# A change to a kernel

A Trainium2 kernel in raw Bass. Each change is traced through the code before it is run; then its result is given, and at the end why.

## The inputs

From the reference program:

~~~python
D_MODEL = 2048
BATCH = 1
SEQ = 256
DEPTH = 1
HEAD_DIM = 128
D_MIX = D_MODEL
POOL_WIDTH = D_MIX // 4
N_POOL_GROUPS = 4
POOL_GROUP_DIM = POOL_WIDTH // N_POOL_GROUPS
POOL_WINDOWS = (2, 4, 8, 16)
ATTN_WIDTH = D_MIX // 2
N_ATTN_HEADS = ATTN_WIDTH // HEAD_DIM
LRU_WIDTH = D_MIX - POOL_WIDTH - ATTN_WIDTH
N_LRU_BLOCKS = 4
LRU_BLOCK_DIM = LRU_WIDTH // N_LRU_BLOCKS
LRU_CONV_WIDTH = 4
LRU_C = 8.0
D_FF = ((8 * D_MODEL // 3 + 255) // 256) * 256
FFN_CONV_WIDTH = 3
Q_BLOCK = 128
N_IN = POOL_WIDTH + 3 * ATTN_WIDTH + N_ATTN_HEADS + 2 * LRU_WIDTH
EPS = 1e-6
DEPTH_2 = 2
CHUNK = 64
N_MEM = 256
N_BRANCH = 4
BRANCH_WIDTH = D_MODEL // 4
N_HEADS = BRANCH_WIDTH // HEAD_DIM
IDX_HEADS = 8
IDX_DIM = 64
TOPK_MAX = 256
ROPE_BASE = 10000.0
W = BRANCH_WIDTH
SPLIT_SIZES = (W, W, W, W, IDX_HEADS * IDX_DIM, IDX_DIM, IDX_HEADS,
               W, W, W, W,
               W, W, W, W,
               W, W,
               N_BRANCH * D_MODEL)
def setup_inputs(seed=0):
    out = dict(first_inputs(seed))
    for name, value in second_inputs(seed + 1).items():
        if name != "x":
            out[name + "_2"] = value
    return out
def setup_inputs(seed=0):
    import zlib
    import numpy as np
    out = dict(_drawn_inputs(seed))
    spreads = {}
    factors = {'lru_conv_b': 4.928,
     'lru_ba': 23.192,
     'lru_bi': 8.0,
     'ffn_conv_b': 7.256,
     'qk_norm_g_2': 8.0,
     'ret_norm_g_2': 5.935,
     'hgrn_norm_g_2': 5.833}
    for name, (base, spread) in spreads.items():
        noise = np.random.default_rng([zlib.crc32(name.encode()), seed]).standard_normal(out[name].shape)
        drawn = base * np.exp(spread * noise) if base else spread * noise
        out[name] = jnp.asarray(drawn.astype(out[name].dtype))
    for name, factor in factors.items():
        out[name] = (out[name] * factor).astype(out[name].dtype)
    return out
~~~

## The kernel

This version passes the check below. Parts that the changes do not touch are left out, as marked.

~~~python
import itertools
from contextlib import ExitStack
import numpy as np
import concourse.bass as bass
from concourse import mybir
F32 = mybir.dt.float32
F32R = mybir.dt.float32r
ALU = mybir.AluOpType
ACT = mybir.ActivationFunctionType
AX = mybir.AxisListType
P = 128
S = 256
TB = S // P
D = 2048
KD = D // P
NW = 512
NB = D // NW
KC = 2
GT = KD // KC
RING = 4
HD = 128
NH = 4
# ... lines 23 to 25 left out
PARTS = 2
AH = D // PARTS
ADA_RING = 5
ADA_SLOTS = (14, 15, 16, 17, 18, 4, 5, 6, 7)
LAYERS = 2
# ... lines 31 to 33 left out
IDX_DIM = 64
# ... lines 35 to 43 left out
SCALE = float(HD) ** -0.5
FRONT = ("mk0", "mv0", "mk1", "x", "y", "p", "q0", "k0", "v0", "q1", "k1", "v1", "o0", "o1", "o2", "o3", "mv1")
F_OUT = FRONT.index("o0")
# ... lines 47 to 56 left out
F_END = [max(t for t, (v, _) in enumerate(F_TILES) if v == u) + 1 for u in range(len(FRONT))]
# ... lines 58 to 69 left out
EARLY = PARTS * M_GATE1
# ... lines 71 to 83 left out
def layer_uses():
    uses, at, acts, dves = [], 0, 0, 0
# ... lines 86 to 137 left out
    def settle(self):
        self.eng.wait_ge(self.sem, self.base + self.count)
# ... lines 140 to 147 left out
def build(nc, t):
    with ExitStack() as ctx:
# ... lines 150 to 160 left out
        R = sb("R", [P, 19456])
        yr = nc.alloc_sbuf_tensor_at("y_parts", [P, 19456], F32R, offset=r_at)
        mk_T = sb("mk_T", [P, LAYERS, NH, S])
# ... lines 164 to 171 left out
        pm_all = ctx.enter_context(nc.psum_tensor("pm", [P, 4, NW], F32))
        pm = [pm_all[:, b, :] for b in range(4)]
        def view(kb, *dims):
            n = int(np.prod(dims))
            assert int(kb * 256) + n <= 19456
            v = R[:, int(kb * 256):int(kb * 256) + n]
            names = "abcd"[:len(dims)]
            if len(dims) == 1:
                return v
            return v.rearrange(f"p ({' '.join(names)}) -> p {' '.join(names)}",
                               **{k: d for k, d in zip(names[1:], dims[1:])})
# ... lines 183 to 188 left out
        def flat(v):
            names = "abcd"[:len(v.shape) - 1]
            return v.rearrange(f"p {' '.join(names)} -> p ({' '.join(names)})")
        def V(name):
            return vec[:, VEC[name][0]:VEC[name][1]]
# ... lines 194 to 197 left out
        ident, ones = C("ident"), C("ones")
# ... lines 199 to 222 left out
        def slot(i, *dims):
            return view(4 * i, *dims)
        mem_f = view(0, KD, S)
# ... lines 226 to 228 left out
        hf_1 = slot(8, KD, S)
        sq_1 = hf_1.rearrange("p k s -> p (k s)").rearrange("p (a d) -> p a d", a=TB)
        c_rows = slot(12, PARTS, AH)
        ada_at = [slot(i, AH) for i in ADA_SLOTS]
        Zx, Zy, Zp = slot(0, TB, NW), slot(2, TB, NW), slot(8, TB, NW)
        X_, Y_, GR, GI, A_, TH = [slot(i, 4, S) for i in (1, 3, 4, 5, 6, 7)]
# ... lines 235 to 238 left out
        QK1 = slot(8, 2, NH, S)
# ... lines 240 to 244 left out
        o_tmp = slot(10, TB, NW)
        mem_f1 = slot(4, KD, S)
        xn_2 = slot(8, TB, D)
        hf_2 = slot(4, KD, S)
        sq_2 = [slot(0, TB, NW), slot(3, TB, NW)]
        con1 = con[:, 2 * P:2 * P + NCON1]
# ... lines 251 to 257 stand in the diff
        w_f = small_w[:, 0:KD * 8].rearrange("p (k n) -> p k n", n=8)
        lru_w = small_w[:, KD * 8:KD * 8 + 2 * 4 * P].rearrange("p (g b n) -> p g b n", g=2, b=4)
        gate_b = view(0, D)
        F_acc = view(8, NB, TB, NW)
        fg_rows = view(24, D)
        sw_hi = view_r(52, KD, SMALL)
        sw_lo = view_r(57, KD, SMALL)
        smallT = view(62, S)
        g_tok = view(24, TB, NW)
        u_tok = view(28, TB, NW)
        g_cv = view(32, 4, S)
        a_f = view(36, 4, S)
# ... lines 270 to 273 left out
        junk = view(36, TB, D)
        U = view(0, 5, TB, NW)
        QK2 = view(20, 2, NH, S)
        PT2 = view(20, NH, TB, S)
        qiT = view(20, 4, S)
        kiT = view(24, S)
        score = view(28, TB, S)
        ki2 = view(30, TB, P)
        small_u = view(31, TB, SMALL)
        br_f = view(32, 4, S)
        m_tmp = view(32, TB, NW)
        rel = view(36, IDX_HEADS, TB, S)
        sg = view(36, NB, TB, NW)
        merged = view(52, TB, D)
# ... lines 288 to 291 left out
        rows_b = view(28, 2, TB, NW)
        rope_t = view(16, TB, NW)
        PT_b = view(28, NH, TB, S)
        T = [view(0, NH, S), view(16, NH, S), view(20, NH, S), view(24, NH, S)]
# ... lines 296 to 301 left out
        vec_in, con_in, late_in, cons1_in, x_in, mem1_in, band_in, fw_in, lw_in = map(
            sem, ("vec_in", "con_in", "late_in", "cons1_in", "x_in", "mem1_in", "band_in", "fw_in", "lw_in"))
# ... lines 304 to 308 left out
        evac_act, evac_dve = map(sem, ("evac_act", "evac_dve"))
        dve_step, act_step = map(sem, ("dve_step", "act_step"))
# ... lines 311 to 314 left out
        hT_hi_done, hm_ready, xr_ready = map(sem, ("hT_hi_done", "hm_ready", "xr_ready"))
# ... lines 316 to 325 left out
        zf_ps, zf_in, zf_out, F_ready, F_ps, F_sb, wf_hi_done, wf_ready = map(
            sem, ("zf_ps", "zf_in", "zf_out", "F_ready", "F_ps", "F_sb", "wf_hi_done", "wf_ready"))
        pool_ps, pool_sb = map(sem, ("pool_ps", "pool_sb"))
        lru_ps, lru_act, lru_dve = map(sem, ("lru_ps", "lru_act", "lru_dve"))
# ... lines 330 to 339 left out
        sw_hi_done, sw_ready, smallT_sb = map(sem, ("sw_hi_done", "sw_ready", "smallT_sb"))
        block = ctx.enter_context(nc.Block())
        END_A, END_B, END_C, END_M = range(1, 5)
        PER_END = 4
        A_FF, A_L, A_PER = 13, 13 + 2 * NFF, IN2 + 16
        V_OUT, V_FF, V_L, V_PER = 2, 2 + NB, 2 + NB + NB * NFF, 16 + NB
# ... lines 346 to 353 stand in the diff
        AT0, AT = 2, 2
        @block.sync
        def _(sp):
            def tile(g, index):
                sp.dma_start(raw[:, g % RING, :], t["w"][index]).then_inc(raw_in[g % RING], 16)
            for g in range(FT):
# ... lines 360 to 371 left out
                if g == 26:
                    sp.dma_start(b_f, t["b_f"]).then_inc(fw_in, 16)
                    sp.dma_start(small_w[:, 0:KD * 8 + 8 * P], t["front_w"]).then_inc(fw_in, 16)
                    sp.dma_start(con1, t["con1"]).then_inc(cons1_in, 16)
                    sp.dma_start(pool_w, t["pool_w"]).then_inc(cons1_in, 16)
# ... lines 377 to 395 left out
        def _(pool):
# ... lines 397 to 404 left out
            pool.wait_ge(lru_ps, 6)
# ... lines 406 to 414 left out
        def _(act):
            def split(group, tiles, first=False):
                for g in tiles:
# ... lines 418 to 420 left out
                    act.activation(w_hi[:, g % RING, :, :].rearrange("p c n -> p (c n)"), raw[:, g % RING, :],
                                   ACT.Copy).then_inc(hi_done, 1)
# ... lines 423 to 434 left out
            def head_std(occ, n):
                act.wait_ge(hss_done, occ + 1)
                act.activation(hrs[:, 0:n], hss[:, 0:n], ACT.Sqrt).then_inc(hstd_done, 1)
            def y_transposed(occ, dest, gain=None):
                for q in range(2):
                    act.wait_ge(y_T_ps, occ * 2 + q + 1)
                    for c in range(2):
                        k = 2 * q + c
                        i = act.activation(dest[:, k, :], pm[2 + q][:, c * S:(c + 1) * S], ACT.Copy,
                                           scale=1.0 if gain is None else gain[:, k:k + 1])
                    i.then_inc(y_T_sb, 1)
            def heads_T(value, banks, dest, scale=1.0):
                for i, b in enumerate(banks):
                    act.wait_ge(T_ps, value + i + 1)
                    act.activation(flat(dest[:, 2 * i:2 * i + 2, :]), pm[b][:, :], ACT.Copy,
                                   scale=scale).then_inc(T_sb, 1)
# ... lines 451 to 454 left out
            def refill(p, src):
                act.activation(flat(hT_hi[:, 2 * p:2 * p + 2, :]), flat(src), ACT.Copy).then_inc(hT_hi_done, 1)
            def refill_at(g):
                p = g - RING - 88
                if p in (0, 1):
                    act.wait_ge(pool_sb, 4)
# ... lines 461 to 464 left out
                if p in (4, 5):
                    act.wait_ge(lru_dve, 5)
# ... lines 467 to 475 left out
            def upto(t):
                nonlocal fed
                while fed < t:
                    g = fed
                    act.wait_ge(raw_in[g % RING], 16 * (g // RING + 1))
                    if g >= RING:
                        act.wait_ge(tile_used, g - RING + 1)
                    act.activation(w_hi[:, g % RING, :, :].rearrange("p c n -> p (c n)"), raw[:, g % RING, :],
                                   ACT.Copy).then_inc(hi_done, 1)
                    u = front_takes.get(g)
                    if u is not None:
                        act.wait_ge(tile_used, F_END[u])
                        act.activation(flat(front_dest[FRONT[u]]), flat(front_bank(u)), ACT.Copy
                                       ).then_inc(evac_act, 1)
                    refill_at(g)
                    fed += 1
            def rows_T(occ, q, dest, scaled):
                act.wait_ge(rowsT_ps, occ * GT + q + 1)
                for c in range(KC):
# ... lines 495 to 497 left out
                    if scaled:
                        i = act.activation(dest[:, k, :], src, ACT.Identity, bias=mod[:, n + 2:n + 3],
                                           scale=mod[:, n:n + 1])
# ... lines 501 to 503 left out
            def attn_at(t, occ, S_, PT):
                def exp(h):
                    act.wait_ge(max_done, occ * NH + h + 1)
                    for tb in range(TB):
                        i = act.activation(S_[:, h, tb, :], S_[:, h, tb, :], ACT.Exp,
                                           bias=nmax[:, 2 * h + tb:2 * h + tb + 1],
                                           accum_out=psum_of[:, 2 * h + tb:2 * h + tb + 1])
                    i.then_inc(exp_done, 1)
                def probs(h):
                    act.wait_ge(P_T_ps, occ * NH + h + 1)
                    act.activation(flat(PT[:, h, :, :]), pm[h][:, :], ACT.Copy).then_inc(P_T_sb, 1)
# ... lines 515 to 528 left out
            def broadcast(h, dest, bank):
                act.wait_ge(bc_ready, h + 1)
                at = (h % 2) * AH
                for n in range(2):
                    act.activation(dest[:, at + n * NW:at + (n + 1) * NW],
                                   pm[bank + n][:, :], ACT.Copy).then_inc(bc_done, 1)
            for p in range(4):
                act.wait_ge(mem_in[p], 16)
                act.activation(flat(hT_hi[:, 4 * p:4 * p + 4, :]), flat(mem_f[:, 4 * p:4 * p + 4, :]), ACT.Copy
# ... lines 538 to 546 left out
            act.activation(spl[:, 0:4], spl[:, 0:4], ACT.Ln, bias=1.0).then_inc(lam_out, 1)
# ... lines 548 to 550 left out
            for q in range(GT):
                upto(14 + q // 3)
                if q == 3:
                    head_std(0, 8)
                rows_T(0, q, hf_1, False)
            upto(19)
            heads_T(0, (1, 2), mk_T[:, 0, :, :], scale=V("mk_g")[:, 0:1])
            def refill_mixed(s):
                act.wait_ge(tile_used, 2 * GT + s + 1)
                act.wait_ge(mod_taken, s + 1)
                for c in range(2):
                    k = 2 * s + c
                    act.activation(hT_hi[:, k, :], hf_1[:, k, :], ACT.Identity, bias=mod[:, 4 * s + 2 + c:4 * s + 3 + c],
                                   scale=mod[:, 4 * s + c:4 * s + c + 1])
                for c in range(2):
                    k = 2 * s + c
                    i = act.activation(hf_1[:, k, :], hf_1[:, k, :], ACT.Identity,
# ... lines 568 to 593 stand in the diff
                for c in range(2):
                    b = 2 * q + c
# ... lines 596 to 621 stand in the diff
                    g = 2 * q + c
# ... lines 623 to 635 stand in the diff
            upto(83)
            broadcast(0, gate_1, 2)
            upto(88)
            y_transposed(0, y_b0)
            upto(90)
            heads_T(8, (0, 1), QK1[:, 0, :, :], scale=SCALE)
            upto(94)
            heads_T(10, (2, 3), QK1[:, 1, :, :])
            attn_at(98, 1, S1, PT1)
            upto(107)
            broadcast(1, gate_1, 2)
            upto(110)
            for q in range(2):
                act.wait_ge(y_T_ps, 2 + q + 1)
                refill(6 + q, pm[2 + q][:, :].rearrange("p (c s) -> p c s", c=2))
            def block_squares_1(n):
                act.wait_ge(xr_ready, n + 1)
# ... lines 653 to 659 stand in the diff
            act.activation(rstd, ssq, ACT.Sqrt).then_inc(std_done, 1)
            act.wait_ge(mod2_ready, 1)
            for q in range(GT):
                upto(135 + q // 2)
                rows_T(1, q, hf_2, True)
            upto(FT + RING)
            def ff_col(name, j, k, n, at=0):
                return vec[:, bass.ds(VEC[name][0] + (j * 4 + k) * n + at, 1)]
            def tap(j):
                for q in range(2):
                    act.wait_ge(ff_ps, j * 4 + q + 1)
                    for c in range(2):
                        k = 2 * q + c
                        i = act.activation(g_cv[:, k, :], pm[q][:, c * S:(c + 1) * S], ACT.Identity,
                                           bias=ff_col("ffn_b", j, k, 1), scale=ff_col("ffn_w", j, k, 3, 2))
# ... lines 675 to 714 left out
            def entry(l, n):
                act.wait_ge(xT_ps, l * NB + n + 1)
                gain = gain_0 if l == 0 else LV("norm_g")
                for c in range(4):
                    k = 4 * n + c
                    i = act.activation(hT_hi[:, k, :], pm[n % 2 * 2 + c // 2][:, c % 2 * S:(c % 2 + 1) * S], ACT.Copy,
                                       scale=gain[:, k:k + 1])
# ... lines 722 to 731 left out
            for l in range(LAYERS):
# ... lines 733 to 739 left out
                def take_use(use):
# ... lines 741 to 746 left out
                    else:
                        if use.n == 0 and use.branch == 0:
                            act.wait_ge(rel_used, (l + 1) * IDX_HEADS)
                        elif use.n == 0:
                            act.wait_ge(evac_dve, v0 + NB * use.branch)
# ... lines 752 to 755 left out
                def upto(t):
                    nonlocal fed
                    while fed < t:
                        split((tile0 + fed) // GT, (fed % GT,))
                        use = TAKES.get(fed)
                        fed += 1
                        if use is not None:
                            take_use(use)
                def attn_at(t, occ, S_, PT):
                    def exp(h):
                        act.wait_ge(max_done, occ * NH + h + 1)
                        for tb in range(TB):
                            i = act.activation(S_[:, h, tb, :], S_[:, h, tb, :], ACT.Exp,
                                               bias=nmax[:, 2 * h + tb:2 * h + tb + 1],
                                               accum_out=psum_of[:, 2 * h + tb:2 * h + tb + 1])
                        i.then_inc(exp_done, 1)
                    def probs(h):
                        act.wait_ge(P_T_ps, occ * NH + h + 1)
                        act.activation(flat(PT[:, h, :, :]), pm[h][:, :], ACT.Copy).then_inc(P_T_sb, 1)
# ... lines 775 to 796 left out
                act.activation(flat(sw_hi), small_w[:, :], ACT.Copy).then_inc(sw_hi_done, 1)
# ... lines 798 to 811 left out
                act.activation(smallT[0:SMALL, :], pm[0][0:SMALL, 0:S], ACT.Copy).then_inc(smallT_sb, 1)
# ... lines 813 to 815 left out
                for tb in range(TB):
                    i = act.activation(small_u[:, tb, :], pm[1][:, tb * SMALL:(tb + 1) * SMALL], ACT.Copy,
                                       scale=rs[:, tb:tb + 1])
                i.then_inc(small_sb, 1)
                upto(T_A + 20)
                for i in range(2):
                    act.wait_ge(idx_ps, l * 3 + i + 1)
                    act.activation(flat(qiT[:, 2 * i:2 * i + 2, :]), pm[i][:, :], ACT.Copy).then_inc(idx_sb, 1)
                act.wait_ge(idx_ps, l * 3 + 3)
                act.activation(kiT, pm[2][:, 0:S], ACT.Copy).then_inc(idx_sb, 1)
                for h in range(IDX_HEADS):
                    upto(T_A + 22 + h // 2)
                    act.wait_ge(rel_ps, l * IDX_HEADS + h + 1)
                    act.activation(flat(rel[:, h, :, :]), pm[h % 4][:, :], ACT.Relu,
                                   scale=float(IDX_DIM) ** -0.5).then_inc(rel_sb, 1)
# ... lines 831 to 853 left out
                for q in range(2):
                    act.wait_ge(T_ps, tb0 + 8 + q + 1)
                    act.activation(flat(T[1][:, 2 * q:2 * q + 2, :]), pm[q][:, :], ACT.Sigmoid).then_inc(T_sb, 1)
# ... lines 857 to 875 left out
                for n in range(NB):
# ... lines 877 to 880 left out
                    act.activation(flat(mT_hi[:, 4 * n:4 * n + 4, :]), flat(pm_all[:, n % 2 * 2:n % 2 * 2 + 2, :]),
                                   ACT.Copy).then_inc(mT_hi_done, 1)
# ... lines 883 to 890 left out
        def _(pe):
# ... lines 892 to 950 left out
            def broadcast(h, bank):
                first = (M_GATE1, M_GATE1 + 8, M_GATE2, M_GATE2 + 8)[h]
                pe.wait_ge(ada_used, PARTS * (first + 8))
# ... lines 954 to 958 left out
            def upto(t):
                nonlocal done
                while done < t:
                    u, j = F_TILES[done]
                    before = BEFORE[u]
                    if j == 0 and before is not None:
                        if FRONT[before].startswith("o"):
                            pe.wait_ge(evac_dve, V_OUT + before - F_OUT + 1)
                        else:
                            pe.wait_ge(evac_act, F_ACTS[before])
                    if j == 0 and FRONT[u] == "p":
                        pe.wait_ge(T_sb, 2)
                    if FRONT[u] == "mk0" and j % 2 == 0:
                        pe.wait_ge(hT_ready, P_MEM0 + j // 2 + 1)
                    if FRONT[u] in ("x", "o0", "mv1"):
                        pe.wait_ge(hT_ready, {"x": P_MIX, "o0": P_Y, "mv1": P_MEM1}[FRONT[u]] + j + 1)
                    pe.wait_ge(lo_done, done + 1)
                    for c in range(KC):
                        k = j * KC + c
                        for tb in range(TB):
                            i = passes(front_bank(u, tb), hT, k, tb, done % RING, c, k == 0, k == KD - 1)
                    i.then_inc(tile_used, 1)
                    done += 1
            def attn_at(t, occ, v, t_value, forget):
                upto(t)
                pe.wait_ge(T_sb, t_value)
                for h in range(NH):
                    for tb in range(TB):
                        out = pm[h][:, tb * S:(tb + 1) * S]
                        pe.matmul(out, QK1[:, 0, h, tb * P:(tb + 1) * P], QK1[:, 1, h, :], start=True, stop=False)
                        i = pe.matmul(out, ident[:, forget + h:forget + h + 1].to_broadcast([P, P]), F_row,
                                      start=False, stop=True)
                    i.then_inc(logit_ps, 1)
                for h in range(NH):
                    upto(t + 3 + h)
                    pe.wait_ge(exp_done, occ * NH + h + 1)
                    for sb_ in range(TB):
                        for tb in range(TB):
                            i = pe.transpose(pm[h][:, sb_ * S + tb * P:sb_ * S + (tb + 1) * P],
                                             S1[:, h, tb, sb_ * P:(sb_ + 1) * P], ident)
# ... lines 999 to 1019 left out
            pe.wait_ge(fw_in, 32)
            pe.wait_ge(T_sb, 4)
            pe.wait_ge(hT_ready, P_MIX + GT)
            pe.wait_ge(wf_ready, 1)
            for k in range(KD):
                out = pm[0][0:8, 0:S]
                pe.matmul(out, wf_hi[:, k, :], hT_hi[:, k, :], start=(k == 0), stop=False)
# ... lines 1027 to 1053 stand in the diff
                    g = 2 * q + c
                    for sb_ in range(TB):
# ... lines 1056 to 1075 stand in the diff
            attn_at(69, 0, Zv[0], 8, 0)
            upto(79)
            broadcast(0, 2)
            upto(84)
            pe.wait_ge(bc_done, 2)
            y_T(0, o1)
            upto(86)
# ... lines 1083 to 1107 left out
            def down(G, j, taken):
                pe.wait_ge(aT_ready, j + 1)
                for n in range(NB):
                    pe.wait_ge(evac_dve, V_FF + j * NB + n - 1)
                    pe.wait_ge(evac_act, taken - (1 if n == 0 else 0))
                    short(G, n, (aT_hi, aT_lo))
            pe.wait_ge(evac_dve, V_FF)
# ... lines 1115 to 1118 left out
            with pe.Fori(0, NFF - 2) as j:
                g0 = G_FF + 2 + j * 3
                pe.wait_ge(evac_act, A_FF + j * 2 + 1)
                pe.wait_ge(evac_dve, V_FF + j * NB - 1)
                group(g0, 0, hT)
                ff_T(j)
                pe.wait_ge(evac_dve, V_FF + j * NB)
# ... lines 1126 to 1130 left out
            pe.wait_ge(evac_dve, V_FF + j * NB - 1)
            group(g0, 0, hT)
            ff_T(j)
            pe.wait_ge(evac_dve, V_FF + j * NB)
# ... lines 1135 to 1138 left out
            for n in range(NB):
                pe.wait_ge(evac_dve, V_FF + j * NB + n - 1)
# ... lines 1141 to 1157 left out
            for n in range(NB):
                pe.wait_ge(evac_dve, V_FF + j * NB + n - 1)
                short(g0 + 3, n, (aT2_hi, aT2_lo), lambda i: entry(0, n - 2) if n >= 2 and i == 0 else None)
            for l in range(LAYERS):
# ... lines 1162 to 1168 left out
                def upto(t):
                    nonlocal done
                    while done < t:
                        u = USE_AT[done]
                        use = USES[u]
                        j = done - use.first
                        b = (l * len(USES) + u) % 2
                        if j == 0:
                            if u < 2:
                                pe.wait_ge(evac_dve, v0 - 1 + u)
                            elif USES[u - 2].kind in ("col", "gate"):
                                pe.wait_ge(evac_act, evac0 + USES[u - 2].acts)
                            else:
                                pe.wait_ge(evac_dve, v0 + USES[u - 2].dves)
                        if use.kind == "branch":
                            lhs = (yT_hi, yT_lo)
                            if j == 0 and use.n == 0:
                                pe.wait_ge(section, end + END_A + use.branch)
                        elif use.kind == "out":
                            lhs = (mT_hi, mT_lo)
                            if use.n == 0 and j % 2 == 0:
                                pe.wait_ge(mT_ready, l * NB + j // 2 + 1)
                        else:
                            lhs = hT
                            if u == 0 and j % 2 == 0:
                                pe.wait_ge(hk_ready, l * NB + j // 2 + 1)
                        pe.wait_ge(lo_done, tile0 + done + 1)
                        for c in range(KC):
                            k = j * KC + c
                            for tb in range(TB):
                                i = passes(pg[b][:, tb, :], lhs, k, tb, done % RING, c, k == 0,
                                           k == use.tiles * KC - 1)
                        i.then_inc(tile_used, 1)
                        done += 1
# ... lines 1203 to 1341 left out
        def _(dve):
            step = Steps(dve, dve_step)
            tt, stt, ts = dve.tensor_tensor, dve.scalar_tensor_tensor, dve.tensor_scalar
            def split(group, tiles):
                for g in tiles:
                    dve.wait_ge(hi_done, group * GT + g + 1)
                    tt(flat(w_lo[:, g % RING, :, :]), raw[:, g % RING, :],
                       flat(w_hi[:, g % RING, :, :]).bitcast(F32), ALU.subtract).then_inc(lo_done, 1)
# ... lines 1350 to 1354 left out
            def split_act(src, hi, lo, sem_):
                step(dve.tensor_copy(hi, src))
                step.settle()
                tt(lo, src, hi.bitcast(F32), ALU.subtract).then_inc(sem_, 1)
            def row_norm(occ, squares):
                dve.wait_ge(ssq_done, squares)
                ts(ssq, ssq, 1.0 / D, EPS, ALU.mult, ALU.add).then_inc(var_done, 1)
# ... lines 1362 to 1369 left out
            def head_std(occ, n):
                ts(hss[:, 0:n], hss[:, 0:n], 1.0 / HD, EPS, ALU.mult, ALU.add).then_inc(hss_done, 1)
                dve.wait_ge(hstd_done, occ + 1)
                step(dve.reciprocal(hrs[:, 0:n], hrs[:, 0:n]))
                step.settle()
# ... lines 1375 to 1388 left out
            dve.sem_inc(evac_dve, 2)
# ... lines 1390 to 1399 left out
            def gain_stage(s):
                dve.wait_ge(ada_used, 4 * PARTS * (s + 1))
                tt(mod[:, 4 * s:4 * s + 2], mod[:, 4 * s:4 * s + 2], V("g_mix")[:, 2 * s:2 * s + 2], ALU.mult
                   ).then_inc(mod_taken, 1)
# ... lines 1404 to 1408 left out
            L0, L1 = V("lb")[:, 0:4], V("lb")[:, 4:8]
            step(tt(t8[:, 0:4], L0, L1, ALU.max))
            step.settle()
            step(tt(t8[:, 4:8], L0, t8[:, 0:4], ALU.subtract))
            step(tt(t8[:, 8:12], L1, t8[:, 0:4], ALU.subtract))
            step.settle()
            step(ts(t8[:, 12:16], V("lam"), -1.0, None, ALU.mult))
            step.settle()
            tt(spl[:, 4:8], V("lam"), t8[:, 12:16], ALU.min).then_inc(lam_in, 1)
# ... lines 1418 to 1420 left out
            for i in range(PARTS * M_GATE2):
                late = i - EARLY
                weighs.setdefault(EARLY_FEEDS[i] if late < 0 else 44 + 87 * late // 96, []).append(i)
            outs_at = {F_END[F_OUT + n] - 1 + RING: n for n in range(NB)}
            def lower(base, p, src):
                dve.wait_ge(hT_hi_done, base + p + 1)
                k = 2 * p
                tt(flat(hT_lo[:, k:k + 2, :]), flat(src), flat(hT_hi[:, k:k + 2, :]).bitcast(F32), ALU.subtract
                   ).then_inc(hT_ready, 1)
            def refill_at(g):
                p = g - RING - 88
                if p in (0, 1):
                    lower(P_Y, p, y_pool[:, 2 * p:2 * p + 2, :])
                if p in (2, 3):
                    lower(P_Y, p, y_b0[:, 2 * p - 4:2 * p - 2, :])
                if p in (4, 5):
                    lower(P_Y, p, y_lru[:, 2 * p - 8:2 * p - 6, :])
                p = g - RING - 120
                if 0 <= p < GT:
                    lower(P_MEM1, p, mem_f1[:, 2 * p:2 * p + 2, :])
                for p in range(2 * (g - FT), 2 * (g - FT) + 2):
                    if 0 <= p < GT:
                        lower(P_FF, p, hf_2[:, 2 * p:2 * p + 2, :])
            def residual(n):
                dve.wait_ge(tile_used, F_END[F_OUT + n])
# ... lines 1446 to 1456 stand in the diff
                    g = fed
# ... lines 1458 to 1469 stand in the diff
                dve.wait_ge(evac_act, F_ACTS[FRONT.index(f"mk{l}")])
                head_squares(flat(mk_tok[l]), flat(mk_sq[l]), 0, 8)
                ts(hss[:, 0:8], hss[:, 0:8], 1.0 / HD, EPS, ALU.mult, ALU.add).then_inc(hss_done, 1)
            def mem_normed(l):
                dve.wait_ge(hstd_done, l + 1)
# ... lines 1475 to 1480 stand in the diff
                tt(flat(hT_lo[:, k:k + 4, :]), flat(src[:, k:k + 4, :]), flat(hT_hi[:, k:k + 4, :]).bitcast(F32),
                   ALU.subtract).then_inc(hT_ready, 1)
            def attn_at(t, occ, S_, mask, forget):
                for h in range(NH):
                    upto(t + h)
                    dve.wait_ge(logit_ps, occ * NH + h + 1)
                    for tb in range(TB):
                        step(stt(S_[:, h, tb, :], pm[h][:, tb * S:(tb + 1) * S],
                                 F_t[:, tb, forget + h:forget + h + 1], mask[:, tb, :], ALU.add, ALU.add))
# ... lines 1490 to 1502 left out
            step(dve.memset(F_row, 0.0))
            for tb in range(TB):
                i = ts(diag[:, tb, :], ident, rstd[:, tb:tb + 1], None, ALU.mult)
# ... lines 1506 to 1511 left out
            step(tt(spl[:, 0:4], spl[:, 0:4], t8[:, 12:16], ALU.add))
            step.settle()
            step(ts(spl[:, 0:4], spl[:, 0:4], -8.0, None, ALU.mult))
            step(tt(t8[:, 0:4], t8[:, 4:8], t8[:, 8:12], ALU.add))
# ... lines 1516 to 1520 left out
            step.settle()
            step(tt(lb[:, 0:4], t8[:, 4:8], t8[:, 4:8], ALU.subtract))
            step(tt(lb[:, 4:8], t8[:, 4:8], t8[:, 8:12], ALU.add))
            step.settle()
            step(tt(lb[:, 4:8], lb[:, 4:8], t8[:, 4:8], ALU.subtract))
            upto(14)
# ... lines 1527 to 1553 stand in the diff
            dve.tensor_tensor_scan(F_row[0:8, :], ones[0:8, 0:1].to_broadcast([8, S]), logf, 0.0, ALU.mult, ALU.subtract
                                   ).then_inc(F_ready, 1)
            upto(55)
            dve.wait_ge(lru_act, 2)
            for k in (2, 1, 0):
                d = 3 - k
                for b in range(4):
                    src = pm[2 + b // 2][:, (b % 2) * S:(b % 2 + 1) * S]
                    step(stt(X_[:, b, d:], src[:, 0:S - d], V("conv_w")[:, 4 * b + k:4 * b + k + 1],
                             X_[:, b, d:], ALU.mult, ALU.add))
                step.settle()
            dve.sem_inc(lru_dve, 1)
            upto(62)
            dve.wait_ge(lru_act, 5)
            for b in range(4):
                step(ts(GR[:, b, :], GR[:, b, :], spl[:, b:b + 1], None, ALU.mult))
            step.settle()
            dve.sem_inc(lru_dve, 1)
# ... lines 1572 to 1595 stand in the diff
            stt(flat(y_lru), flat(GR), 0.5, flat(X_), ALU.mult, ALU.mult).then_inc(lru_dve, 1)
            dve.wait_ge(F_sb, 1)
            dve.wait_ge(cons1_in, 16 * 2)
            attn_at(73, 0, S1, causal, 0)
            upto(82)
            attn_out(0, o1, final=y_ready)
# ... lines 1602 to 1605 left out
            for q in range(2):
                lower(P_Y, 6 + q, pm[2 + q][:, :].rearrange("p (c s) -> p c s", c=2))
            upto(131)
            dve.wait_ge(ada_used, PARTS * M_GATE2)
            scales = mod[:, M_FF:M_GATE2].rearrange("p (s c) -> p s c", c=4)[:, :, 0:2]
            tt(scales, scales, V("g_ffn").rearrange("p (s c) -> p s c", c=2), ALU.mult).then_inc(mod2_ready, 1)
            upto(132)
            dve.wait_ge(ssq_done, FRONT_SSQ)
            step(dve.tensor_reduce(ssq, ssq_n.rearrange("p (a n) -> p a n", a=TB), AX.X, ALU.add))
# ... lines 1615 to 1627 left out
            def conv(j):
# ... lines 1629 to 1636 left out
                dve.sem_inc(ff_conv, 1)
# ... lines 1638 to 1645 left out
            def down_out(G, j, n):
                dve.wait_ge(tile_used, G * GT + 2 * n + 2)
                F_ = F_acc[:, n, :, :]
                dve.wait_ge(evac_dve, V_FF + j * NB + n)
                tt(F_, F_, pg[n % 2][:, :, :], ALU.add).then_inc(evac_dve, 1)
# ... lines 1651 to 1706 left out
            def ff_out(n):
# ... lines 1708 to 1710 left out
                dve.wait_ge(evac_dve, V_FF + (NFF - 1) * NB + n + 1)
                step(tt(F_, F_, gate_b[:, n * NW:(n + 1) * NW].unsqueeze(1).to_broadcast([P, TB, NW]), ALU.mult))
                step.settle()
                xs = x[:, :, n * NW:(n + 1) * NW]
                tt(xs, xs, F_, ALU.add).then_inc(xb_ready, 1)
# ... lines 1716 to 1730 left out
            dve.sem_inc(waited, 1)
# ... lines 1732 to 1739 left out
            for l in range(LAYERS):
# ... lines 1741 to 1745 left out
                def merge(use):
# ... lines 1747 to 1752 left out
                    if use.branch == 0:
                        tt(m, pg[b][:, :, :], sg[:, n, :, :], ALU.mult).then_inc(evac_dve, 1)
                        return
                    tt(m_tmp, pg[b][:, :, :], sg[:, n, :, :], ALU.mult).then_inc(evac_dve, 1)
                    dve.wait_ge(evac_dve, v0 + use.dves)
# ... lines 1758 to 1763 left out
                def add_out(use):
                    b = (l * len(USES) + USES.index(use)) % 2
                    dve.wait_ge(tile_used, tile0 + use.end)
                    xs = x[:, :, use.n * NW:(use.n + 1) * NW]
                    tt(xs, xs, pg[b][:, :, :], ALU.add).then_inc(evac_dve, 1)
                    dve.wait_ge(evac_dve, v0 + use.dves)
                    dve.sem_inc(xb_ready, 1)
                def upto(t):
                    nonlocal fed
                    while fed < t:
                        split((tile0 + fed) // GT, (fed % GT,))
                        use = ENDS.get(fed - RING)
                        fed += 1
                        if use is not None and use.kind == "branch":
                            merge(use)
                        elif use is not None and use.kind == "out":
                            add_out(use)
# ... lines 1781 to 1797 left out
                def branch_out(n, o, z, t):
# ... lines 1799 to 1805 left out
                    tt(yT_lo, br_f, yT_hi.bitcast(F32), ALU.subtract).then_inc(section, 1)
# ... lines 1807 to 1815 left out
                tt(flat(sw_lo), small_w[:, :], flat(sw_hi).bitcast(F32), ALU.subtract).then_inc(sw_ready, 1)
# ... lines 1817 to 1819 left out
                if l == 0:
# ... lines 1821 to 1828 left out
                    dve.sem_inc(x_normed, 1)
# ... lines 1830 to 1832 left out
                else:
# ... lines 1834 to 1836 left out
                    ts(ssq, ssq, 1.0 / D, EPS, ALU.mult, ALU.add).then_inc(var_done, 1)
# ... lines 1838 to 1841 left out
                dve.sem_inc(rs_ready, 1)
# ... lines 1843 to 1874 left out
                for r in range(ROUNDS):
                    upto(T_A + 30 + 3 * r // 2)
                    dve.sem_inc(waited, 1)
# ... lines 1878 to 1880 left out
                    dve.sem_inc(waited, 1)
# ... lines 1882 to 1957 left out
                ts(flat(T[0]), flat(T[1]), -1.0, 1.0, ALU.mult, ALU.add).then_inc(K_ready, 1)
# ... lines 1959 to 2010 left out
                for n in range(NB):
                    upto(T_Y[3] + 8 + 2 * n)
                    dve.wait_ge(mT_hi_done, l * NB + n + 1)
                    tt(flat(mT_lo[:, 4 * n:4 * n + 4, :]), flat(pm_all[:, n % 2 * 2:n % 2 * 2 + 2, :]),
                       flat(mT_hi[:, 4 * n:4 * n + 4, :]).bitcast(F32), ALU.subtract).then_inc(mT_ready, 1)
# ... lines 2016 to 2058 left out
def kernel(**inputs):
# ... lines 2060 to 2083 left out
    for l in range(LAYERS):
        w2 = a["w_in_2"][l]
        sizes = (512, 512, 512, 512, 512, 72, 512, 512, 512, 512, 512, 512, 512, 512, 512, 512)
        at = np.concatenate([[0], np.cumsum(sizes)])
# ... lines 2088 to 2130 left out
~~~

## The check

Each version is built for the chip and then run in the instruction-level simulator with its race detector on. The run must end, and the outputs must be finite and agree with the reference within bounds. A version can fail by a data race, a semaphore race, a deadlock, NaN or inf, wrong values, a read of memory that it has not written, or a refusal by the build. The simulator fills memory that was never written with NaN and refuses most reads of bytes that still belong to an earlier tile.

## Change 1, to the kernel above

~~~diff
--- before.py
+++ after.py
@@ -251,7 +251,7 @@
         causal = con1[:, 0:TB * S].rearrange("p (a s) -> p a s", a=TB)
         pool_w = mv[:, 1, 0, :].rearrange("p (g d) -> p g d", g=4)
         F_row = mv[:, 1, 1, 0:S]
-        zf, logf = view(12, S)[0:8, :], view(13, S)[0:8, :]
+        zf, logf = view(16, S)[0:8, :], view(17, S)[0:8, :]
         wf_hi, wf_lo = view_r(5, KD, 8), view_r(5.5, KD, 8)
         F_t = sc[:, 240:256].rearrange("p (a h) -> p a h", a=TB)
         b_f = sc[0:8, 288:289]
@@ -346,8 +346,7 @@
         HN0, HN = 2, 4
         P_MEM0, P_MIX, P_Y, P_MEM1, P_FF = 0, 4, 12, 20, 28
         FRONT_SSQ = TB + TB * NB
-        EARLY_FEEDS = [2 + 41 * i // EARLY for i in range(EARLY)]
-        READY = [max(EARLY_FEEDS[4 * PARTS * (s + 1) - 1] + 1, 20 + s) for s in range(GT)]
+        EARLY_FEEDS = [2 + 38 * i // EARLY for i in range(EARLY)]
         def front_bank(u, tb=slice(None)):
             b = BANK[FRONT[u]]
             return pm_all[:, 2:4, :][:, tb, :] if b == 2 else pg[b][:, tb, :]
@@ -568,26 +567,27 @@
                                        bias=mod[:, 4 * s + 2 + c:4 * s + 3 + c],
                                        scale=mod[:, 4 * s + c:4 * s + c + 1])
                 i.then_inc(hT_hi_done, 1)
-            for s in range(GT):
-                if s == 5:
-                    upto(31)
-                    head_std(1, 8)
-                if s == 6:
-                    upto(35)
-                    act.wait_ge(fw_in, 32)
-                    act.activation(flat(wf_hi), flat(w_f), ACT.Copy).then_inc(wf_hi_done, 1)
-                    upto(37)
-                    heads_T(2, (0, 1), mk_T[:, 1, :, :], scale=V("mk_g")[:, 1:2])
-                upto(READY[s])
+            for s in range(5):
+                upto((23, 24, 25, 26, 29)[s])
                 refill_mixed(s)
-            upto(49)
+            upto(31)
+            head_std(1, 8)
+            upto(33)
+            refill_mixed(5)
+            upto(35)
+            act.wait_ge(fw_in, 32)
+            act.activation(flat(wf_hi), flat(w_f), ACT.Copy).then_inc(wf_hi_done, 1)
+            upto(37)
+            heads_T(2, (0, 1), mk_T[:, 1, :, :], scale=V("mk_g")[:, 1:2])
+            upto(38)
+            refill_mixed(6)
+            upto(43)
+            refill_mixed(7)
+            upto(52)
             act.wait_ge(zf_in, 1)
             act.activation(logf, logf, ACT.Exp).then_inc(zf_out, 1)
             act.wait_ge(zf_out, 1)
             act.activation(logf, logf, ACT.Ln, bias=1.0).then_inc(zf_out, 1)
-            upto(52)
-            act.wait_ge(F_ps, 1)
-            act.activation(flat(F_t), pm[0][:, 0:TB * 8], ACT.Copy, scale=-1.0).then_inc(F_sb, 1)
             upto(54)
             for q in range(2):
                 act.wait_ge(lru_ps, q + 1)
@@ -596,26 +596,28 @@
                     i = act.activation(X_[:, b, :], pm[2 + q][:, c * S:(c + 1) * S], ACT.Identity,
                                        bias=V("conv_b")[:, b:b + 1], scale=V("conv_w")[:, 4 * b + 3:4 * b + 4])
                 i.then_inc(lru_act, 1)
-            upto(56)
             for q in range(2):
                 act.wait_ge(lru_ps, q + 3)
                 act.activation(flat(Y_)[:, q * NW:(q + 1) * NW], pm[q][:, :], ACT.Copy).then_inc(lru_act, 1)
-            for gate, (dst, bias) in enumerate(((GR, "ba"), (GI, "bi"))):
-                upto(60 + gate)
-                act.wait_ge(lru_ps, gate + 5)
-                for b in range(4):
-                    i = act.activation(dst[:, b, :], pm[2 * gate + b // 2][:, (b % 2) * S:(b % 2 + 1) * S],
-                                       ACT.Sigmoid, bias=V(bias)[:, b:b + 1])
-                i.then_inc(lru_act, 1)
-            upto(63)
+            upto(59)
             for q in range(2):
                 act.wait_ge(pool_ps, q + 1)
                 act.activation(flat(pool_d[:, 2 * q:2 * q + 2, :]), pm[q][:, :],
                                ACT.Copy).then_inc(pool_sb, 1)
+            for gate, (dst, bias) in enumerate(((GR, "ba"), (GI, "bi"))):
+                upto(61 + gate)
+                act.wait_ge(lru_ps, gate + 5)
+                for b in range(4):
+                    i = act.activation(dst[:, b, :], pm[2 - 2 * gate + b // 2][:, (b % 2) * S:(b % 2 + 1) * S],
+                                       ACT.Sigmoid, bias=V(bias)[:, b:b + 1])
+                i.then_inc(lru_act, 1)
+            upto(65)
+            act.wait_ge(F_ps, 1)
+            act.activation(flat(F_t), pm[0][:, 0:TB * 8], ACT.Copy, scale=-1.0).then_inc(F_sb, 1)
             act.wait_ge(lru_dve, 2)
             act.activation(flat(A_), flat(GR), ACT.Exp).then_inc(lru_act, 1)
             act.activation(flat(TH), flat(GR), ACT.Tanh, scale=-1.0).then_inc(lru_act, 1)
-            upto(65)
+            upto(66)
             for q in range(2):
                 act.wait_ge(pool_ps, q + 3)
                 for c in range(2):
@@ -623,13 +625,12 @@
                     i = act.activation(y_pool[:, g, :], pm[2 + q][:, c * S:(c + 1) * S], ACT.Copy,
                                        scale=V("pool_scale")[:, g:g + 1])
                 i.then_inc(pool_sb, 1)
-            upto(67)
+            upto(69)
+            heads_T(4, (0, 1), QK1[:, 0, :, :], scale=SCALE)
             act.wait_ge(lru_dve, 3)
             act.activation(flat(TH), flat(TH), ACT.Sqrt).then_inc(lru_act, 1)
             act.wait_ge(lru_dve, 4)
             act.activation(flat(GR), flat(GR), ACT.Tanh, scale=0.7978845608028654).then_inc(lru_act, 1)
-            upto(68)
-            heads_T(4, (0, 1), QK1[:, 0, :, :], scale=SCALE)
             upto(70)
             heads_T(6, (2, 3), QK1[:, 1, :, :])
             attn_at(74, 0, S1, PT1)
@@ -653,7 +654,7 @@
                 for tb in range(TB):
                     act.activation(sq_2[n % 2][:, tb, :], x[:, tb, n * NW:(n + 1) * NW], ACT.Square,
                                    accum_out=ssq_n[:, tb * NB + n:tb * NB + n + 1]).then_inc(ssq_done, 1)
-            for n, at in enumerate((115, 117, 125, 132)):
+            for n, at in enumerate((116, 118, 126, 132)):
                 upto(at)
                 block_squares_1(n)
             act.wait_ge(var_done, 2)
@@ -1027,27 +1028,13 @@
                 pe.matmul(out, wf_lo[:, k, :], hT_hi[:, k, :], start=False, stop=False)
                 i = pe.matmul(out, wf_hi[:, k, :], hT_lo[:, k, :], start=False, stop=(k == KD - 1))
             i.then_inc(zf_ps, 1)
-            upto(50)
-            pe.wait_ge(F_ready, 1)
-            for tb in range(TB):
-                i = pe.transpose(pm[0][:, tb * 8:(tb + 1) * 8], F_row[0:8, tb * P:(tb + 1) * P], ident[0:8, 0:8])
-            i.then_inc(F_ps, 1)
-            upto(52)
+            upto(51)
             pe.wait_ge(evac_act, F_ACTS[FRONT.index("p")])
             transposes(Zx, (2, 3), lru_ps)
-            upto(54)
-            pe.wait_ge(F_sb, 1)
+            pe.wait_ge(zf_in, 1)
             transposes(Zy, (0, 1), lru_ps)
-            upto(58)
+            upto(55)
             pe.wait_ge(lru_act, 4)
-            pe.wait_ge(lru_dve, 1)
-            for gate in range(2):
-                for b in range(4):
-                    i = pe.matmul(pm[2 * gate + b // 2][:, (b % 2) * S:(b % 2 + 1) * S], lru_w[:, gate, b, :],
-                                  X_[:, b, :], start=True, stop=True)
-                i.then_inc(lru_ps, 1)
-            upto(61)
-            pe.wait_ge(lru_act, 5)
             pe.wait_ge(band_in, 16)
             for q in range(2):
                 for c in range(2):
@@ -1056,20 +1043,34 @@
                         i = pe.matmul(pm[q][:, c * S:(c + 1) * S], Zp[:, sb_, g * P:(g + 1) * P],
                                       band[:, sb_, g, :], start=(sb_ == 0), stop=(sb_ == 1))
                 i.then_inc(pool_ps, 1)
-            upto(63)
-            pe.wait_ge(lru_act, 6)
+            for gate in range(2):
+                upto(58 + gate)
+                if gate == 0:
+                    pe.wait_ge(lru_dve, 1)
+                else:
+                    pe.wait_ge(pool_sb, 2)
+                for b in range(4):
+                    i = pe.matmul(pm[2 - 2 * gate + b // 2][:, (b % 2) * S:(b % 2 + 1) * S], lru_w[:, gate, b, :],
+                                  X_[:, b, :], start=True, stop=True)
+                i.then_inc(lru_ps, 1)
+            upto(62)
+            pe.wait_ge(lru_act, 5)
+            pe.wait_ge(cons1_in, 16 * 2)
             for q in range(2):
-                pe.wait_ge(pool_sb, q + 1)
                 for c in range(2):
                     g = 2 * q + c
                     i = pe.matmul(pm[2 + q][:, c * S:(c + 1) * S], pool_w[:, g, :], pool_d[:, g, :],
                                   start=True, stop=True)
                 i.then_inc(pool_ps, 1)
-            upto(65)
-            pe.wait_ge(pool_sb, 2)
+            pe.wait_ge(lru_act, 6)
+            pe.wait_ge(F_ready, 1)
+            for tb in range(TB):
+                i = pe.transpose(pm[0][:, tb * 8:(tb + 1) * 8], F_row[0:8, tb * P:(tb + 1) * P], ident[0:8, 0:8])
+            i.then_inc(F_ps, 1)
+            upto(66)
+            pe.wait_ge(F_sb, 1)
             pe.wait_ge(evac_act, F_ACTS[FRONT.index("q0")])
             transposes(Zq[0], (0, 1), T_ps)
-            upto(66)
             pe.wait_ge(pool_sb, 4)
             pe.wait_ge(evac_act, F_ACTS[FRONT.index("k0")])
             transposes(Zk[0], (2, 3), T_ps)
@@ -1446,11 +1447,10 @@
                 dve.wait_ge(bc_done, 4)
                 xs = x[:, :, n * NW:(n + 1) * NW]
                 gb = gate_1[:, n * NW:(n + 1) * NW].unsqueeze(1).to_broadcast([P, TB, NW])
-                step(tt(o_tmp, front_bank(F_OUT + n), gb, ALU.mult))
-                step.settle()
-                tt(xs, xs, o_tmp, ALU.add).then_inc(evac_dve, 1)
+                tt(o_tmp, front_bank(F_OUT + n), gb, ALU.mult).then_inc(evac_dve, 1)
                 dve.wait_ge(evac_dve, V_OUT + n + 1)
-                dve.sem_inc(xr_ready, 1)
+                tt(xs, xs, o_tmp, ALU.add).then_inc(xr_ready, 1)
+                dve.wait_ge(xr_ready, n + 1)
             def upto(t):
                 nonlocal fed
                 while fed < t:
@@ -1458,12 +1458,12 @@
                     dve.wait_ge(hi_done, g + 1)
                     tt(flat(w_lo[:, g % RING, :, :]), raw[:, g % RING, :],
                        flat(w_hi[:, g % RING, :, :]).bitcast(F32), ALU.subtract).then_inc(lo_done, 1)
+                    if g in outs_at:
+                        residual(outs_at[g])
                     for i in weighs.get(g, ()):
                         if i == 0:
                             dve.wait_ge(c_ready, 1)
                         weigh(i)
-                    if g in outs_at:
-                        residual(outs_at[g])
                     refill_at(g)
                     fed += 1
             def mem_squares(l):
@@ -1475,6 +1475,8 @@
                 step(dve.reciprocal(hrs[:, 0:8], hrs[:, 0:8]))
                 step.settle()
                 by_head(flat(mk_tok[l]), flat(mk_tok[l]), hrs[:, 0:8], 8, hn_ready)
+            def mixed_low(s):
+                lower(P_MIX, s, hf_1[:, 2 * s:2 * s + 2, :])
             def lower_4(p, src):
                 dve.wait_ge(hT_hi_done, p + 1)
                 k = 4 * (p % 4)
@@ -1527,27 +1529,41 @@
             mem_squares(0)
             upto(15)
             mem_normed(0)
-            for s in range(GT):
-                if s == 5:
-                    upto(30)
-                    mem_squares(1)
-                    upto(32)
-                    mem_normed(1)
-                if s == 6:
-                    upto(36)
-                    dve.wait_ge(wf_hi_done, 1)
-                    tt(flat(wf_lo), flat(w_f), flat(wf_hi).bitcast(F32), ALU.subtract).then_inc(wf_ready, 1)
-                upto(READY[s])
+            for s in range(4):
+                upto(20 + s)
                 gain_stage(s)
-                upto(READY[s] + 1)
-                lower(P_MIX, s, hf_1[:, 2 * s:2 * s + 2, :])
-            upto(48)
+            for s in range(3):
+                upto(24 + s)
+                mixed_low(s)
+            gain_stage(4)
+            upto(27)
+            mixed_low(3)
+            upto(30)
+            mixed_low(4)
+            gain_stage(5)
+            mem_squares(1)
+            upto(32)
+            mem_normed(1)
+            upto(34)
+            mixed_low(5)
+            upto(35)
+            gain_stage(6)
+            upto(36)
+            dve.wait_ge(wf_hi_done, 1)
+            tt(flat(wf_lo), flat(w_f), flat(wf_hi).bitcast(F32), ALU.subtract).then_inc(wf_ready, 1)
+            upto(39)
+            mixed_low(6)
+            upto(40)
+            gain_stage(7)
+            upto(44)
+            mixed_low(7)
+            upto(51)
             dve.wait_ge(fw_in, 32)
             dve.wait_ge(zf_ps, 1)
             step(ts(zf, pm[0][0:8, 0:S], b_f, None, ALU.add))
             step.settle()
             stt(logf, zf, -1.0, zf, ALU.mult, ALU.min).then_inc(zf_in, 1)
-            upto(50)
+            upto(53)
             dve.wait_ge(zf_out, 2)
             step(stt(logf, zf, 0.0, logf, ALU.min, ALU.subtract))
             step.settle()
@@ -1572,24 +1588,24 @@
             upto(63)
             dve.wait_ge(lru_act, 6)
             step(tt(flat(GI), flat(GI), flat(X_), ALU.mult))
-            upto(65)
+            upto(66)
             dve.wait_ge(lru_act, 8)
             step(tt(flat(GR), flat(Y_), flat(Y_), ALU.mult))
             step.settle()
             step(ts(flat(GR), flat(GR), 0.044715, 1.0, ALU.mult, ALU.add))
             step(tt(flat(X_), flat(A_), flat(A_), ALU.mult))
             step.settle()
-            upto(66)
+            upto(67)
             stt(flat(TH), flat(X_), 1.0, flat(TH), ALU.add, ALU.mult).then_inc(lru_dve, 1)
             dve.wait_ge(lru_dve, 3)
             tt(flat(GR), flat(GR), flat(Y_), ALU.mult).then_inc(lru_dve, 1)
-            upto(68)
+            upto(69)
             dve.wait_ge(lru_act, 9)
             step(tt(flat(GI), flat(GI), flat(TH), ALU.mult))
             step.settle()
             for b in range(4):
                 step(dve.tensor_tensor_scan(X_[:, b, :], A_[:, b, :], GI[:, b, :], 0.0, ALU.mult, ALU.add))
-            upto(70)
+            upto(71)
             dve.wait_ge(lru_act, 10)
             step(stt(flat(GR), flat(GR), 1.0, flat(Y_), ALU.add, ALU.mult))
             step.settle()
~~~

### Trace

1. Hunks, in order.
- `zf, logf` move from `view(12)`, `view(13)` to `view(16)`, `view(17)`.
- `EARLY_FEEDS` factor goes from 41 to 38; `READY` goes.
- Act: the eight `refill_mixed` calls get fixed feeds; the `logf` activations go to 52.
- Act: the `F_t` copy goes from 52 to 65; `pool_d` copies come before the gates; gate banks become `2 - 2 * gate`; `heads_T(4)` comes before Sqrt.
- Act: `block_squares_1` feeds are 116, 118, 126, 132.
- PE: the order is now Zx, Zy, band matmuls, gates, `pool_w`, F transposes, Zq, Zk; banks `pm[0..3]`.
- DVE: `residual` increments `evac_dve` after the product and `xr_ready` on the add; it precedes `weigh` in a feed.
- DVE: `mixed_low` and `gain_stage` are scheduled by hand; later `upto` numbers move.

2. Does the new `zf`/`logf` place collide? `slot(i)` is `view(4 * i)`, so blocks 16 and 17 lie in slot 4, which is `GR` and also an `ADA_SLOTS` entry and the start of `mem_f1`. The old place was in `Y_` (slot 3). `GR` is first written by Act after `lru_ps` 5. PE gives that count after `pe.wait_ge(lru_dve, 1)`, and DVE's `sem_inc(lru_dve, 1)` follows the settled convolutions, which follow the scan that reads `logf`. The Trainium skill's PSUM page calls the VectorE queue strict FIFO, and the settle covers later instructions of that queue, so the scan has finished reading. Act's Exp and Ln precede the sigmoid on Act, and DVE consumed them through `zf_out` 2. The old `Y_` place needed the F wait before Zy; now Zy needs only `pm[0]` free, and `pe.wait_ge(zf_in, 1)` gives that, since `stt` follows the settled read of `pm[0]`.

3. Can an adaLN slab still be in slot 4 at feed 51? With four `mod` columns per stage and eight stages, `M_GATE1` is 32 and `EARLY` 64. The last early slab, i = 63, has 38*63//64 = 37, feed 39. The late slabs start at 44; their slot choice is left out. `ADA_RING = 5` fits five slots 14 to 18 for them, but this is not printed. `mem_f1` must wait for the LRU to finish with its slots in either version.

4. Does each `gain_stage(s)` come after its slabs on DVE? It waits for `ada_used` 8(s+1). Slab 8(s+1)-1 is weighed in feed 6, 10, 15, 20, 25, 29, 34, 39 for s = 0..7, so `upto` must have reached 7, 11, 16, 21, 26, 30, 35, 40. The calls stand after 20, 21, 22, 23, 26, 30, 35, 40. Stages 4 to 7 fit exactly; no stage waits for a slab queued behind it.

5. Do the refills deadlock? Act feeding g needs `tile_used` g-3; DVE feeding g needs `hi_done` g+1; PE tile g needs `lo_done` g+1. `F_TILES` is left out; a round robin of x, y, p from 24 fits the visible numbers (x stage j at 24+3j).
- s = 0: gain at DVE 20, refill at Act 23, low half at DVE 24. x0 can run.
- s = 3: gain 23, refill at Act 26, low at DVE 27.
- s = 4: gain at DVE 26 after low halves 0 to 2, whose refills stand at Act 23, 24, 25. Act 29 needs 25 tiles, so x0 only. DVE 30 then needs Act 30, after that refill, and 27 tiles, before x1.
- s = 5: gain and squares at DVE 30; Act 31 does `head_std(1, 8)`; refill at 33; low at DVE 34.
- s = 6: gain 35, refill 38, low 39. s = 7: gain 40, refill 43, low 44. Act 43 needs 39 tiles, before x5.

`refill_mixed(s)` still waits for tile 16+s, and `hT_hi_done` still rises in stage order, as `lower(P_MIX, s, ...)` counts. No cycle appears.

6. PSUM banks, in PE order. Zx into (2,3) follows the evacuation of p. Zy into (0,1) follows `zf_in`; `pm[1]` was released by `T_sb` 4. Band matmuls into `pm[0]`, `pm[1]` wait for `lru_act` 4, which covers the X_ and Y_ copies. Gate 0 is now in 2 - 0 = banks 2, 3; DVE's convolution reads those banks, closed by `lru_dve` 1. Gate 1 is in banks 0, 1, where Act reads the band results; `pool_sb` 2 closes that. `pool_w` into 2, 3 waits for `lru_act` 5, the GR sigmoid. F transposes into `pm[0]` wait for `lru_act` 6, the GI sigmoid. Zq into (0,1) waits for `F_sb`; Zk into (2,3) for `pool_sb` 4. Act's formula `pm[2 - 2 * gate + b // 2]` matches PE's.

7. Do counts keep their meaning? `lru_act` is X 1-2, Y 3-4, GR 5, GI 6, Exp 7, Tanh 8, Sqrt 9, Tanh 10: the same. `pool_ps` 1-2 are band and 3-4 `pool_w`; `pool_d` is complete for all of `pool_w` through gate 1's `pool_sb` 2. `lru_ps` 6 is still gate 1, so the visible Pool wait still follows the last use of `lru_w`. The bytes it then touches are left out. `pool_w` itself now has `cons1_in` 32, both DMAs complete.

8. Feeds 51 to 74 as a chain. DVE 51 gives `zf_in`; Act at 52 needs only 48 tiles. Act 54 takes X and Y at once; PE's Zy follows `zf_in`, with no Act feed beyond 54 needed. Act 59 needs 55 tiles; DVE 55 needs Act 55, reachable with 51 tiles, so PE reaches 55, then bands and `pool_sb`. PE 58 and 59 need DVE in `upto(62)`, and Act has fed 59. Act 61 needs 57 tiles and 62 needs 58. DVE at 62 waits for `lru_act` 5, then gives `lru_dve` 2; PE 62 follows. Act 65 needs 61 tiles, then `F_ps`, whose waits are earlier Act work. Act then issues Exp and Tanh. DVE 66 needs Act 66, which follows them. Act 69 needs 65 tiles, given by DVE 66. PE 66 then does Zq, since `F_sb` was issued at Act 65. DVE 67 gives `lru_dve` 3 and 4 without needing Sqrt; Act takes heads, Sqrt, Tanh. DVE 71 needs Act 71, reached in Act's run to 74 with 68 tiles; PE 69 needs only DVE 69. The chain advances.

9. `residual`: could a reader of `x` pass early? `evac_dve` now means the product is out of PSUM; PE needs precisely that to reuse the bank. The next DVE line waits on it before the add reads `o_tmp`. The add carries `xr_ready`, and `block_squares_1` waits for n+1 of it. The following `dve.wait_ge(xr_ready, n + 1)` protects the next `o_tmp` write. The total is 2 + 4 = 6 = `V_FF`. The gate broadcast needs late slab 31, feed 44 + 28 = 72, well before the residuals, so putting `residual` ahead of `weigh` closes no loop. Act's later square feeds only move waits later, and the fourth is unchanged.

10. `heads_T(4)` writes slot 8, where Zp was. The band matmuls precede Zq's transposes on PE, and Act waits for `T_ps`; PE matmuls complete in order by the skill's TensorE page. The read is over.

11. Weighing: no fault was found. The riskiest new access is `logf` in `GR`, closed by the scan's place ahead of `dve.sem_inc(lru_dve, 1)` and PE's wait on it before gate 0. What remains open is in left-out lines: `F_TILES`, late adaLN slots, and the place of `pool_d`. The version is expected to pass.

Verdict before the run: it passes the check (chance of passing: 85 in 100).

### Result

The version passed the check. It also gave the right result on a Trainium2 chip.

## Why change 1 passed

A near version failed with a data race:

~~~text
RaceCondition: Single-core race (core 0)
WRITE(R) without proper synchronization with prior op READ(R) which is DVE instruction #257, but this WRITE is only synchronized with DVE instructions through #250.
Prior Instruction I-17329 : DVE TensorScalarPtr wait:S[zf_out]>=2 out=[dt.float32@R_set+3328:[[19456, 8], [1, 256]]] in=[dt.float32@R_set+3072:[[19456, 8], [1, 256]], 0, dt.float32@R_set+3328:[[19456, 8], [1, 256]]] op0=AluOpType.min reverse0=False op1=AluOpType.subtract reverse1=False apply_transpose=False is_tensor_scalar_addr=False is_scalar_tensor_tensor=True is_tensor_tensor_scan=False negate_second_output=False  update:S[dve_step]++1
[cut]
~~~

From that version to this one:

~~~diff
--- before.py
+++ after.py
@@ -252,5 +252,5 @@
         pool_w = mv[:, 1, 0, :].rearrange("p (g d) -> p g d", g=4)
         F_row = mv[:, 1, 1, 0:S]
-        zf, logf = view(12, S)[0:8, :], view(13, S)[0:8, :]
+        zf, logf = view(16, S)[0:8, :], view(17, S)[0:8, :]
         wf_hi, wf_lo = view_r(5, KD, 8), view_r(5.5, KD, 8)
         F_t = sc[:, 240:256].rearrange("p (a h) -> p a h", a=TB)
~~~

The riskiest place is the weakened wait before Zy. The starting kernel kept `zf` and `logf` at `view(12)` and `view(13)`, inside `Y_`. There `pe.wait_ge(F_sb, 1)` before `transposes(Zy, (0, 1), lru_ps)` held the `Y_` copies until the scan had read `logf`. The change waits only for `zf_in`, which the first `stt` gives. The later `step(stt(logf, zf, 0.0, logf, ALU.min, ALU.subtract))` and the scan still read those rows.

The near version has the old place. Its message shows the read I-17329, DVE #257, at `R_set+3072` and `+3328` (blocks 12 and 13), with the write ordered only through #250. The write is cut off; likely it is Act's `flat(Y_)` copy for q = 0, which covers both blocks.

At `view(16)` and `view(17)` the rows lie in `GR`. Its first printed write after them is the sigmoid, behind `lru_ps` 5, behind `pe.wait_ge(lru_dve, 1)`, behind DVE's settled convolutions, which follow the scan. Rule: a buffer may be rewritten by another engine only behind a semaphore raised after its last reader has finished. The message shows it, and the PSUM page's strict FIFO for VectorE supports the link from scan to convolutions. The version also gave the right result on the chip.

The trace in hindsight. The forecast was right. Step 2 decided it: it named the old place in `Y_`, the weaker wait before Zy, and `lru_dve` 1 guarding `GR`.

Two counts are false. Step 5, "27 tiles, before x1": DVE 30 needs Act's feed of g = 29, hence `tile_used` 26. Step 8, "run to 74 with 68 tiles": Act 71 feeds g = 70 and needs 67. Step 8 also says that the waits of `F_ps` are earlier Act work; one of them, `pe.wait_ge(F_ready, 1)`, is on DVE's scan, which comes earlier too. None of these opens a cycle.

Step 5's tile order was a guess at left-out `F_TILES`, and step 3 rested on unprinted late slab slots. The pass shows neither broke this version; it does not confirm the guessed order.

To carry over. When a schedule change replaces a late wait with an earlier one, list every later read of scratch that shares bytes with the buffer the wait released, and check that its new place is guarded by an increment after the last of them.
